# A change to a kernel

A Trainium2 kernel in Tile. Each change is traced through the code before it is run; then its result is given, and at the end why.

## The inputs

From the reference program:

~~~python
D_MODEL = 1024
BATCH = 1
SEQ = 512
DEPTH = 1
D_CONV = 1024
CONV_K = 31
D_RNN = 1280
LRU_HEADS = 16
LRU_BLOCK = D_RNN // LRU_HEADS
LRU_CONV_K = 4
LRU_C = 8.0
D_FF = ((int(math.ceil(8 * D_MODEL / 3)) + 255) // 256) * 256
IN_SPLITS = (2 * D_CONV, D_RNN, D_RNN, D_MODEL, D_MODEL)
D_IN = sum(IN_SPLITS)
EPS = 1e-6
kernel_name = "hybrid_conformer_conv_rglru_gated_block"
_drawn_inputs = setup_inputs
def setup_inputs(seed: int = 0) -> dict:
    key = jax.random.key(seed)
    ks = jax.random.split(key, 32)
    f32 = jnp.float32
    L = DEPTH
    def nrm(k, shape, fan_in, scale=1.0):
        return jax.random.normal(k, shape, f32) * (scale * fan_in ** -0.5)
    def small(k, shape, s=0.02):
        return jax.random.normal(k, shape, f32) * s
    x = jax.random.normal(ks[0], (BATCH, SEQ, D_MODEL), f32)
    a0 = jax.random.uniform(ks[16], (L, D_RNN), f32, 0.9, 0.999)
    lru_lambda = jnp.log(a0) - jnp.log1p(-a0)
    return {
        "x": x,
        "norm1_g": 1.0 + small(ks[1], (L, D_MODEL)),
        "w_in": nrm(ks[2], (L, D_MODEL, D_IN), D_MODEL),
        "b_in": small(ks[3], (L, D_IN)),
        "conv_dw_w": nrm(ks[4], (L, CONV_K, D_CONV), CONV_K),
        "conv_dw_b": small(ks[5], (L, D_CONV)),
        "conv_ln_g": 1.0 + small(ks[6], (L, D_CONV)),
        "conv_ln_b": small(ks[7], (L, D_CONV)),
        "conv_w_out": nrm(ks[8], (L, D_CONV, D_MODEL), D_CONV),
        "conv_b_out": small(ks[9], (L, D_MODEL)),
        "lru_conv_w": nrm(ks[10], (L, LRU_CONV_K, D_RNN), LRU_CONV_K),
        "lru_conv_b": small(ks[11], (L, D_RNN)),
        "lru_wa": nrm(ks[12], (L, LRU_HEADS, LRU_BLOCK, LRU_BLOCK), LRU_BLOCK),
        "lru_ba": small(ks[13], (L, D_RNN)),
        "lru_wx": nrm(ks[14], (L, LRU_HEADS, LRU_BLOCK, LRU_BLOCK), LRU_BLOCK),
        "lru_bx": small(ks[15], (L, D_RNN)),
        "lru_lambda": lru_lambda,
        "lru_w_out": nrm(ks[17], (L, D_RNN, D_MODEL), D_RNN),
        "w_mix_out": nrm(ks[18], (L, D_MODEL, D_MODEL), D_MODEL),
        "norm2_g": 1.0 + small(ks[19], (L, D_MODEL)),
        "ffn_w1": nrm(ks[20], (L, D_MODEL, D_FF), D_MODEL),
        "ffn_w3": nrm(ks[21], (L, D_MODEL, D_FF), D_MODEL),
        "ffn_w2": nrm(ks[22], (L, D_FF, D_MODEL), D_FF),
        "norm_f_g": 1.0 + small(ks[23], (D_MODEL,)),
    }
def setup_inputs(seed=0):
    import zlib
    import numpy as np
    out = dict(_drawn_inputs(seed))
    spreads = {}
    factors = {'norm1_g': 5.179,
     'b_in': 2.971,
     'conv_dw_b': 16.362,
     'conv_ln_g': 40.078,
     'conv_ln_b': 42.212,
     'conv_b_out': 30.379,
     'lru_conv_b': 11.073,
     'lru_ba': 41.321,
     'lru_bx': 35.742,
     'norm2_g': 16.303,
     'norm_f_g': 24.489}
    for name, (base, spread) in spreads.items():
        noise = np.random.default_rng([zlib.crc32(name.encode()), seed]).standard_normal(out[name].shape)
        drawn = base * np.exp(spread * noise) if base else spread * noise
        out[name] = __import__('jax').numpy.asarray(drawn.astype(out[name].dtype))
    for name, factor in factors.items():
        out[name] = (out[name] * factor).astype(out[name].dtype)
    return out
~~~

## The kernel

This version passes the check below. Parts that the changes do not touch are left out, as marked.

~~~python
from contextlib import ExitStack
import concourse.bass as bass
import concourse.tile as tile
from concourse import mybir
from concourse.masks import make_identity
from concourse._compat import with_exitstack
F32 = mybir.dt.float32
F32R = mybir.dt.float32r
AF = mybir.ActivationFunctionType
ALU = mybir.AluOpType
P = 128
T = 512
D = 1024
DC = 1024
DR = 1280
DF = 2816
KC = 31
KL = 4
EPS = 1e-6
LRU_C = 8.0
NH, HB = 16, 80
NT = T // P
ND = D // P
NR = DR // P
NF = DF // P
SLOTS, SHORT, GATES = 59, 5, 6
RAW = 4
HL = 5
AHEAD = 4
WARM = 14
FEW, MANY = 32, 112
LAG = 12
STARTED = ((0, 2, 4), (5, 7, 9, 10))
BEGUN = tuple(k for ks in STARTED for k in ks)
ADDED = tuple(k for k in BEGUN if k)
WIDE = tuple(range(1, 11))
APART = (("b21", 9), ("b21", 10))
SUMS_FROM, SUMS_AHEAD = 7, 3
GATES_AT = 6
SEED_AT = 4
LATE_FIRST, LATE_AHEAD = 4, 2
SUMS_AT, SUMS_STEP, SUMS_LAG, STORE_LAG = 4, 3, 2, 4
ROWS = [
    ("norm1_g", 8), ("lru_lambda", 10), ("b_in", 52), ("lru_ba", 10), ("lru_bx", 10),
    ("conv_dw_b", 8), ("conv_ln_g", 8), ("conv_ln_b", 8), ("conv_b_out", 8), ("lru_conv_b", 10),
    ("norm2_g", 8), ("lru_conv_w", 40), ("conv_dw_w", 248),
]
N_FIRST = 5
def gate_pieces():
    out = []
    for j in range(5):
        lo, hi = P * j, P * (j + 1)
        heads = range(lo // HB, (hi - 1) // HB + 1)
        main, runs, blocks, at = [], [], [], 0
        for h in heads:
            c0, c1 = max(lo, HB * h), min(hi, HB * (h + 1))
            main.append((c0 - lo, c1 - c0, c0 - lo, c1 - c0, h, c0 - HB * h, c0 - HB * h))
            for r0, r1 in ((HB * h, c0), (c1, HB * (h + 1))):
                if r1 > r0:
                    assert r0 // P == (r1 - 1) // P
                    runs.append((at, r1 - r0, r0 // P, r0 % P))
                    blocks.append((at, r1 - r0, c0 - lo, c1 - c0, h, r0 - HB * h, c0 - HB * h))
                    at += r1 - r0
        assert at == (112 if j % 2 else FEW)
        out.append((main, runs, blocks))
    return out
@with_exitstack
def tile_block(ctx, tc, a, out):
    nc = tc.nc
    pool = lambda name, bufs, **k: ctx.enter_context(tc.tile_pool(name=name, bufs=bufs, **k))
    consts = pool("consts", 1)
    raws = pool("raws", RAW)
    hls = pool("hls", HL)
    wsums = pool("wsums", 2)
    psum = pool("psum", 6, space=bass.MemoryType.PSUM)
    psum2 = pool("psum2", 2, space=bass.MemoryType.PSUM)
    def tiles(tag, bufs):
        p_ = pool(tag, bufs)
        return lambda name, dtype=F32: p_.tile([P, T], dtype, tag=tag, name=name)
    longt, shortt, gatet = tiles("long", SLOTS), tiles("short", SHORT), tiles("gate", GATES)
    def pairt(name, dtype=F32R):
        return longt(f"{name}h", dtype), longt(f"{name}l", dtype)
    def bank(name):
        return psum.tile([P, T], F32, tag="mm", name=name)
    def bank2(name):
        return psum2.tile([P, T], F32, tag="cv", name=name)
    vec, act, pe, pool_e = nc.vector, nc.scalar, nc.tensor, nc.gpsimd
    newest = {}
    def sub(eng, o, x, y):
        return eng.tensor_tensor(out=o, in0=x, in1=y, op=ALU.subtract)
    def split_to(h, l, full, eng, copy=act.copy):
        copy(h, full)
        if eng is vec and "tie" in newest:
            with tc.issue_after(newest["tie"]):
                last = sub(eng, l, full, h.bitcast(F32))
        else:
            last = sub(eng, l, full, h.bitcast(F32))
        if eng is pool_e:
            newest["sub"] = last.ins
        return h, l, last
    def split(name, full, eng, p_=None, copy=act.copy):
        p_ = p_ or pairt(name)
        return split_to(*p_, full, eng, copy)[:2]
    chunks = []
    held = {}
    emitted = [0]
    def wchunk(key, src, kt, cols, where="hl", lo=pool_e, after=None):
        chunks.append((key, src, kt, cols, where, lo, after))
    class Later:
        def tensor_tensor(self, **operands):
            self.operands = operands
    class InHalves:
        def tensor_tensor(self, out, in0, in1, op):
            for cs in (slice(0, T), slice(T, 2 * T)):
                last = pool_e.tensor_tensor(out=out[:, cs], in0=in0[:, cs], in1=in1[:, cs], op=op)
            return last
    def emit_chunk(copy=act.copy, lo_by=None):
        if emitted[0] == GATES_AT:
            load_gates()
        key, src, kt, cols, where, lo, after = chunks[emitted[0]]
# ... lines 121 to 125 left out
        else:
            raw = raws.tile([P, 1024], F32, tag="raw", name=f"raw_{key}")
# ... lines 128 to 140 left out
        elif where != "long":
            hl = hls.tile([P, 2, 1024], F32R, tag="hl", name=f"hl_{key}")
# ... lines 143 to 151 left out
    def emit_to(n, copy=act.copy, lo_by=None):
        while emitted[0] < min(len(chunks), n):
            emit_chunk(copy, lo_by)
    def weights(key, ahead=AHEAD):
        i = next(i for i, c in enumerate(chunks) if c[0] == key)
        emit_to(i + 1 + ahead)
        return held.pop(key)
    w_in = a["w_in"][0].rearrange("(k p) n -> p k n", p=P)
    def w_in_chunk(m):
        wchunk(f"in{m}", w_in[:, :, m * P : (m + 1) * P], ND, P)
    GLU, RX, RG, GA, GB = 0, 16, 26, 36, 44
    pieces = gate_pieces()
    dram = ctx.enter_context(tc.tile_pool(name="dram", bufs=1, space=bass.MemoryType.DRAM))
    both = dram.tile([DR, 2 * HB], F32, tag="both", name="both")
    gate_rows = both.rearrange("r (g n) -> r g n", g=2)
    def load_gates():
      with tc.issue_after(newest["load"]):
        for gi, name in enumerate(("lru_wa", "lru_wx")):
            nc.sync.dma_start(gate_rows[:, gi, :], a[name][0].rearrange("h r n -> (h r) n"))
# ... lines 171 to 173 left out
        def load(raw):
            pool_e.memset(raw[:, :512], 0.0)
            v = gate_view(raw[:, :512])
            for ei, blk in ((0, main), (1, blocks)):
                for r, nr, c, ncol, h, hr, hc in blk:
                    at_ = HB * (h + 8 * (j // 5)) + hr
                    nc.sync.dma_start(v[r : r + nr, :, ei, c : c + ncol], gate_rows[at_ : at_ + nr, :, hc : hc + ncol])
        def below(rv, h):
            if j % 5 % 2 == 0:
                x, y_ = (gate_view(v)[:, :, 1, :] for v in (rv, h))
                vec.tensor_copy(y_[FEW : 2 * FEW], x[:FEW])
                sub(pool_e, y_[2 * FEW : 3 * FEW], x[:FEW], y_[:FEW].bitcast(F32))
        wchunk(f"gate{j}", load, 1, 512, after=below)
    ORDER = """u0 u1 rx0 rx1 gb0 rx2 u2 g0 rx3 gb1 g1 u3 rx4 g2 gb2 r0 r1 u4 g3 rx5 rg0 g4 rx6 rg1 r2 r3 u5 g5 rx7
        gb3 rg2 rx8 g6 rg3 u6 r4 r5 g7 rx9 gb4 rg4 u7 g8 r6 r7 rg5 gb5 g9 rg6 gb6 r8 r9 rg7 gb7 ga0 rg8 ga1 rg9
        ga2 ga3 ga4 ga5 ga6 ga7""".split()
    ORDER = [(t.rstrip("0123456789"), int(t.lstrip("abcdefghijklmnopqrstuvwxyz"))) for t in ORDER]
# ... lines 191 to 200 left out
        for hf in range(2):
# ... lines 202 to 205 left out
    class Quartered:
        def __init__(self, name, w, kh, lo, parts=()):
# ... lines 208 to 210 left out
            self.sums = [dram.tile([P, len(kept) * T], F32, tag=f"{name}s_{k}", name=f"{name}s_{k}") for k in range(kh)]
            self.at = {}
            def quarter(n, k):
                if n[0] == "t":
                    return self.sums_at(n, k)
                i, h = int(n[1]) - 1, int(n[2]) - 1
                return w[:, k + kh * i, h * T : (h + 1) * T]
            def chunk(key, of):
                def load(raw_t):
                    for i, q in enumerate(of):
                        nc.sync.dma_start(raw_t[:, i * T : (i + 1) * T], quarter(*q))
                for i, q in enumerate(of):
                    self.at[q] = (f"{name}{key}", i)
                wchunk(f"{name}{key}", load, len(of), T, lo=lo)
# ... lines 225 to 231 left out
        def sums_at(self, n, k, c0=0, c1=T):
            at = T * [n_ for n_ in ("t2", "t1", "t4", "t3") if n_ not in self.parts].index(n)
            return self.sums[k][:, at + c0 : at + c1]
        def order(self):
            return [j for k in range(self.kh) for j in (k, k + self.kh)]
        def get(self, k, *names, ahead=AHEAD):
            out = []
            for n in names:
                if n in self.parts:
                    out.append(self.parts[n][k])
                    continue
                key, i = self.at[n, k]
                if key not in self.loaded:
                    self.loaded[key] = weights(key, ahead)
                h, l = self.loaded[key]
                out.append((h[:, i, :], l[:, i, :]))
            return out
        loaded = {}
        def make_sums(self, k):
            q = [raws.tile([P, 1024], F32, tag="raw", name=f"{self.name}ws{k}_{i}") for i in range(2)]
# ... lines 252 to 266 left out
    KF = NF // 2
    def f_quarter(n, k, w_, c0, c1):
        c, j = 4 * (int(n[1]) - 1), k + KF * (int(n[2]) - 1)
        return w_[:, c + c0 : c + c1, j * P : (j + 1) * P]
    f_raw = {}
    def f_load(n, k, raw=None):
        if raw is None:
            p_, tag = (wsums, "wsum") if n in ("b12", "b22") else (raws, "raw")
            raw = p_.tile([P, 1024], F32, tag=tag, name=f"raw_f{n}_{k}")
        for i, w_ in enumerate((w1, w3)):
            nc.sync.dma_start(raw[:, i * T : (i + 1) * T].rearrange("p (k n) -> p k n", k=4), f_quarter(n, k, w_, 0, 4))
        f_raw[n, k] = raw
    def f_sum(n, k):
        o, x = {"t1": ("b12", "b11"), "t2": ("b12", "b22"), "t3": ("b11", "t2"), "t4": ("b21", "t2")}[n]
        q, y = f_raw[o, k], f_raw[x, k]
        if n == "t3":
            sub(vec, q, y, q)
        elif n == "t4" and k in ADDED:
            pool_e.dma_start(out=q, in_=y, accum_op=ALU.add)
        else:
            vec.tensor_tensor(out=q, in0=q, in1=y, op=ALU.add)
        f_raw[n, k] = q
    def f_chunk(n, k):
        again = k in BEGUN
# ... lines 291 to 304 left out
        def after(rv, h):
            if n == "t1":
                f_sum("t2", k)
                f_sum("t3", k)
            if n == ("t1" if k in ADDED else "b22") and again:
                f_sum("t4", k)
            elif n == "b21" and not again:
                f_sum("t4", k)
# ... lines 313 to 317 left out
    F_PAIRS = list(range(KF))
    F_ORDER = []
    for k, before in zip(F_PAIRS, [None] + F_PAIRS):
# ... lines 321 to 327 left out
    def make_out_sums():
# ... lines 329 to 331 left out
        while todo or sums_due:
# ... lines 333 to 335 left out
            if todo and n >= SUMS_AT and (n - SUMS_AT) % SUMS_STEP == 0:
                k, c = todo.pop(0)
                raw = wsums.tile([P, 1024], F32, tag="wsum", name=f"ows{k}_{c}")
# ... lines 339 to 344 left out
                def sums(raw=raw, k=k, c=c):
                    q11, q12, q21, q22 = (raw[:, 256 * m : 256 * m + 256] for m in range(4))
                    with tc.issue_after(newest["sub"]):
                        sub(pool_e, q22, q22, q12)
                        sub(pool_e, q12, q12, q11)
                        pool_e.tensor_tensor(out=q11, in0=q22, in1=q11, op=ALU.add)
                        sub(pool_e, q21, q21, q11)
                def store(raw=raw, k=k, c=c):
                    with tc.issue_after(newest["load"]):
                        nc.sync.dma_start(
                            outq.sums[k][:, :].rearrange("p (m n) -> p m n", m=4)[:, :, c : c + 256],
                            raw.rearrange("p (m n) -> p m n", m=4),
                        )
# ... lines 358 to 361 left out
    x2_kept = [[dram.tile([P, T], F32, tag=f"x2k{t}{h}", name=f"x2k{t}{h}") for h in range(2)] for t in range(NT)]
    n_rows = sum(n for _, n in ROWS)
    n_first = sum(n for _, n in ROWS[:N_FIRST])
    par = consts.tile([P, n_rows], F32, name="par")
    starts = (0, ROWS[0][1], n_first)
    def row_at(c):
        b = sum(c >= s_ for s_ in starts) - 1
        return b + (c - starts[b]) // P, (c - starts[b]) % P
    at, col, parts = 0, {}, []
# ... lines 371 to 381 left out
    def load_rows(i):
        lo, m, src = parts[i]
        b, r = row_at(lo)
        nc.sync.dma_start(rowt[b][r : r + m, :P], src)
    x_nat = a["x"].rearrange("b (t p) d -> p (b t) d", p=P)
    x_rows = [wsums.tile([P, 2 * T], F32, tag="wsum", name=f"x{t}") for t in range(2)]
    xt = [[v[:, h * T : (h + 1) * T] for h in range(2)] for v in x_rows]
    xt += [[longt(f"x{t}{h}") for h in range(2)] for t in range(2, NT)]
    def load_x(t):
        if t < len(x_rows):
            nc.sync.dma_start(x_rows[t], x_nat[:, t, :])
            return
        for h in range(2):
            nc.sync.dma_start(xt[t][h], x_nat[:, t, h * T : (h + 1) * T])
    eps_t = consts.tile([P, 1], F32, name="eps_t")
    vec.memset(eps_t, EPS)
    warm = consts.tile([P, 1], F32, name="warm")
    act.activation(warm, eps_t, AF.Sqrt)
    ident = consts.tile([P, P], F32, name="ident")
    make_identity(nc, ident)
    ones = consts.tile([P, P], F32, name="ones")
    vec.memset(ones, 1.0)
    onesr = consts.tile([P, P], F32R, name="onesr")
    act.copy(onesr, ones)
    wp = bank2("warm")
    for _ in range(WARM):
# ... lines 408 to 411 left out
    load_rows(first[0])
    def rows_turned(c0, c1, now=True):
        pt = bank2(f"par_ps{c0}")
        for c in range(c0, c1, P):
            m = min(P, c1 - c)
            pe.transpose(pt[:, c - c0 : c - c0 + m], rowt[row_at(c)[0]][:m, :P], ident[:m, :m])
        if now:
            vec.tensor_copy(par[:, c0:c1], pt[:, : c1 - c0])
        return pt
    def pc(name, i):
        return par[:, col[name] + i : col[name] + i + 1]
    def mm3(ps, ws, xs, lo_behind=0):
        n = 3 * len(ws)
        i = 0
        three = [((wh, xh), (wh, xl), (wl, xh)) for (wh, wl), (xh, xl) in zip(ws, xs)]
        if lo_behind:
            his, los = [q[:2] for q in three], [q[2:] for q in three]
            three = [q for k in range(len(ws) + lo_behind) for q in his[k : k + 1] + los[max(0, k - lo_behind) : max(0, k - lo_behind + 1)]]
        for l, r in (q for qs in three for q in qs):
            pe.matmul(ps, l, r, start=i == 0, stop=i == n - 1)
            i += 1
    def w_tiles(key, kt, ahead=AHEAD):
        h, l = weights(key, ahead)
        return [(h[:, k, :], l[:, k, :]) for k in range(kt)]
    stats = consts.tile([P, 3 * NT, 3], F32, name="stats")
    n_stats = [0]
    def rstd_begin(half, junk):
        i = n_stats[0]
        n_stats[0] += 1
        ss, r = stats[:, i, :2], stats[:, i, 2:3]
        act.activation(junk, half, AF.Square, accum_out=ss[:, 0:1])
        vec.tensor_scalar(out=ss[:, 0:1], in0=ss[:, 0:1], scalar1=1.0 / D, scalar2=EPS, op0=ALU.mult, op1=ALU.add)
        return ss, r
    def rstd_end(begun, half, junk):
        ss, r = begun
        act.activation(junk, half, AF.Square, accum_out=ss[:, 1:2])
        act.activation(r, ss[:, 1:2], AF.Sqrt, scale=1.0 / D, bias=ss[:, 0:1])
        vec.reciprocal(r, r)
        return r
    held_banks = {}
    def turn(ps, rows, hf, t, c):
        src = rows[2 * hf + t][c // 4][:, (c % 4) * P : (c % 4 + 1) * P]
        pe.transpose(ps[:, t * P : (t + 1) * P], src, ident)
    def turn_half(name, rows, gname, dest, hf, bk, some=range(ND), full=None):
        cs = slice(hf * 256, hf * 256 + 256)
        for c in some:
            if c in held_banks:
                ps = held_banks.pop(c)
                turn(ps, rows, hf, 1, c)
            else:
                ps = bk[c % len(bk)](f"{name}{hf}{c}")
                for t in range(2):
                    turn(ps, rows, hf, t, c)
            g = pc(gname, c)
            h, l = (v[:, cs] for v in dest[c])
            if full:
                f = full[c][:, cs]
                newest["half"] = act.activation(f, ps[:, :256], AF.Copy, scale=g).ins
                _, _, last = split_to(h, l, f, vec)
                continue
            if c == 0 and hf == 1:
                vec.tensor_scalar(out=h, in0=ps[:, :256], scalar1=g, scalar2=None, op0=ALU.mult)
            else:
                act.activation(h, ps[:, :256], AF.Copy, scale=g)
            last = vec.scalar_tensor_tensor(out=l, in0=ps[:, :256], scalar=g, in1=h.bitcast(F32), op0=ALU.mult, op1=ALU.subtract)
        return last.ins
    def parts_of(pair_tiles, cs=slice(0, T)):
        return [(h[:, cs], l[:, cs]) for h, l in pair_tiles]
    h1p = [pairt(f"h1{c}") for c in range(ND)]
    def norm1_begin(t):
        junk = [shortt(f"n1j{t}{h}") for h in range(2)]
        return rstd_begin(xt[t][0], junk[0]), junk
    def norm1_sums(t):
        ss, r = stats[:, n_stats[0], :2], stats[:, n_stats[0], 2:3]
        n_stats[0] += 1
        junk = [shortt(f"n1j{t}{h}") for h in range(2)]
        act.activation(junk[0], xt[t][0], AF.Square, accum_out=ss[:, 0:1])
        vec.tensor_tensor_reduce(
            out=junk[1], in0=xt[t][1], in1=xt[t][1], scale=1.0 / D, scalar=EPS,
            op0=ALU.mult, op1=ALU.add, accum_out=ss[:, 1:2],
        )
        act.activation(r, ss[:, 0:1], AF.Sqrt, scale=1.0 / D, bias=ss[:, 1:2])
        return r
    def norm1_scaled(t, h, r, eng=vec):
        v = xt[t][h]
        if eng is vec:
            vec.tensor_scalar(out=v, in0=v, scalar1=r, scalar2=None, op0=ALU.mult)
        else:
            act.activation(v, v, AF.Copy, scale=r)
    def norm1_rows(t, between=None, shared=False, begun=None):
        st, junk = begun or norm1_begin(t)
        if between:
# ... lines 504 to 507 left out
        vec.tensor_scalar(out=xt[t][0], in0=xt[t][0], scalar1=r, scalar2=None, op0=ALU.mult)
# ... lines 509 to 515 left out
    HALVES = [slice(0, 256), slice(256, 512)]
    EARLY = 1
    LO_BEHIND = (2, ND)
    EARLY_IN = [(GLU + j + 8 * o) for j in range(EARLY) for o in range(2)]
    early = []
    def early_mm(i, hf):
        m = EARLY_IN[i]
        if hf == 0:
            early.append((m, w_tiles(f"in{m}", ND, 0), bank(f"z{m}")))
        _, ws, ps = early[i]
        mm3(ps[:, HALVES[hf]], ws, parts_of(h1p, HALVES[hf]), LO_BEHIND[i] if hf == 0 else 0)
    c4, c8 = (consts.tile([P, NR], F32, name=n) for n in ("c4", "c8"))
    bh = consts.tile([P, 2, NR], F32, name="bh")
    lru_t = consts.tile([P, 3, NR], F32, name="lru_t")
# ... lines 530 to 533 left out
        vec.tensor_scalar(out=e, in0=lam, scalar1=-1.0, scalar2=None, op0=ALU.mult)
        vec.tensor_tensor(out=ab, in0=lam, in1=e, op=ALU.max)
# ... lines 536 to 538 left out
        vec.tensor_scalar(out=q, in0=ab, scalar1=2.0, scalar2=None, op0=ALU.add)
        vec.reciprocal(q, q)
        vec.tensor_tensor(out=s, in0=q, in1=ab, op=ALU.mult)
        vec.tensor_tensor(out=q, in0=q, in1=s, op=ALU.mult)
        vec.tensor_tensor(out=s2, in0=q, in1=ab, op=ALU.mult)
        n_terms = 9
        vec.tensor_scalar(out=po, in0=s2, scalar1=1.0 / (2 * n_terms - 1), scalar2=None, op0=ALU.mult)
        for k in range(n_terms - 2, 0, -1):
            vec.scalar_tensor_tensor(out=po, in0=po, scalar=1.0 / (2 * k + 1), in1=s2, op0=ALU.add, op1=ALU.mult)
        vec.scalar_tensor_tensor(out=s, in0=po, scalar=1.0, in1=s, op0=ALU.add, op1=ALU.mult)
        vec.tensor_scalar(out=e, in0=e, scalar1=0.0, scalar2=0.5, op0=ALU.max, op1=ALU.mult)
        vec.tensor_tensor(out=cc, in0=e, in1=s, op=ALU.add)
        vec.tensor_scalar(out=c8, in0=cc, scalar1=-LRU_C, scalar2=None, op0=ALU.mult)
        vec.tensor_scalar(out=c4, in0=cc, scalar1=-LRU_C / 2, scalar2=None, op0=ALU.mult)
    ET = mybir.EngineType
    with tc.manual_schedule(engines={ET.PE, ET.Activation, ET.DVE, ET.SP}):
        def turned_first(channels):
            for c in channels:
                held_banks[c] = (bank2 if c == 3 else bank)(f"tx0{c}")
                turn(held_banks[c], xt, 0, 0, c)
# ... lines 559 to 586 left out
        _, ws, ps = early[0]
        for c, (w_, x_) in enumerate(zip(ws, parts_of(h1p, HALVES[1]))):
# ... lines 589 to 597 left out
    h1 = parts_of(h1p)
    def b_in(m):
        return pc("b_in", m)
    ready = {m: ps for m, _, ps in early}
    def in_mm(m):
        if m in ready:
            return ready.pop(m)
        ws = w_tiles(f"in{m}", ND)
        ps = bank(f"z{m}")
        mm3(ps, ws, h1)
        return ps
    u = []
    un = []
    def dw(c, s):
        return pc("conv_dw_w", (KC - 1 - s) * 8 + c)
    def beside():
        tot = None
        for c0 in range(0, 8, 2):
            while len(u) < c0 + 2:
                yield
            cs = (c0, c0 + 1)
            acc = {}
            for c in cs:
                acc[c] = bank2(f"cv{c}")
                act.activation(acc[c], u[c], AF.Identity, scale=dw(c, 0), bias=pc("conv_dw_b", c))
            for s in range(1, KC):
                for c in cs:
                    vec.scalar_tensor_tensor(out=acc[c][:, s:], in0=u[c][:, : T - s], scalar=dw(c, s), in1=acc[c][:, s:], op0=ALU.mult, op1=ALU.add)
                    yield
            for c in cs:
                act.copy(u[c], acc[c])
                yield
        uc = u
        def column_mean(name, tot, scale):
            ps = bank2(f"{name}p")
            for i, v in enumerate(tot):
                pe.matmul(ps, onesr, v, start=i == 0, stop=i == 1)
            act.activation(ps, ps, AF.Copy, scale=scale)
            return ps
        def pause(n):
            for _ in range(n):
                yield
        tot = longt("lnmt")
        vec.tensor_tensor(out=tot, in0=uc[0], in1=uc[1], op=ALU.add)
        for c in range(2, 8):
            yield
            vec.tensor_tensor(out=tot, in0=tot, in1=uc[c], op=ALU.add)
        tot = split("lnms", tot, vec)
        yield from pause(LAG)
        mean = column_mean("lnm", tot, 1.0 / DC)
        yield
        tot = longt("lnvt")
        for c in range(8):
            sub(vec, uc[c], uc[c], mean)
            q = tot if c == 0 else shortt(f"sq{c}")
            act.activation(q, uc[c], AF.Square)
            yield
            if c:
                vec.tensor_tensor(out=tot, in0=tot, in1=q, op=ALU.add)
                yield
        tot = split("lnvs", tot, vec)
        yield from pause(LAG)
        rs = column_mean("lnv", tot, 1.0 / DC)
        act.activation(rs, rs, AF.Sqrt, bias=eps_t)
        vec.reciprocal(rs, rs)
        yield from pause(5)
        for c in range(8):
            vec.tensor_tensor(out=uc[c], in0=uc[c], in1=rs, op=ALU.mult)
            yield
            act.activation(uc[c], uc[c], AF.Silu, scale=pc("conv_ln_g", c), bias=pc("conv_ln_b", c))
            un.append(split(f"un{c}", uc[c], vec))
            yield
    side = beside()
    def run_beside(n):
        for _ in range(n):
            next(side, None)
    def glu(j):
        pv = in_mm(GLU + j)
        run_beside(6 if j > 1 else 0)
        pg = in_mm(GLU + 8 + j)
        sg = shortt(f"sg{j}")
        act.activation(sg, pg, AF.Sigmoid, bias=b_in(GLU + 8 + j))
        uj = longt(f"u{j}")
        vec.scalar_tensor_tensor(out=uj, in0=pv, scalar=b_in(GLU + j), in1=sg, op0=ALU.add, op1=ALU.mult)
        u.append(uj)
        run_beside(6 if j else 0)
    xb, xbp = [], []
    def rx(j):
        ps = in_mm(RX + j)
        act.activation(ps, ps, AF.Identity, bias=b_in(RX + j))
        o = longt(f"xb{j}")
        lw = lambda s: pc("lru_conv_w", (KL - 1 - s) * NR + j)
        act.activation(o, ps, AF.Identity, scale=lw(0), bias=pc("lru_conv_b", j))
# ... lines 691 to 693 left out
        p_ = pairt(f"xb{j}")
# ... lines 695 to 715 left out
    hs = xb
    def gates(j):
# ... lines 718 to 720 left out
        for g in range(2):
# ... lines 722 to 730 left out
            for k, (l, r) in enumerate(mms):
                pe.matmul(ps, l, r, start=k == 0, stop=k == len(mms) - 1)
            banks.append(ps)
        r_, i_ = banks
        th = gatet(f"th{j}")
        act.activation(th, r_, AF.Tanh, scale=0.5, bias=bh[:, 0, j : j + 1])
        act.activation(i_, i_, AF.Tanh, scale=0.5, bias=bh[:, 1, j : j + 1])
        A = gatet(f"ea{j}")
        act.activation(A, th, AF.Exp, scale=c8[:, j : j + 1], bias=c8[:, j : j + 1])
        act.activation(r_, th, AF.Tanh, scale=c4[:, j : j + 1], bias=c4[:, j : j + 1])
        vec.scalar_tensor_tensor(out=r_, in0=A, scalar=1.0, in1=r_, op0=ALU.add, op1=ALU.mult)
        vec.scalar_tensor_tensor(out=xb[j], in0=i_, scalar=1.0, in1=xb[j], op0=ALU.add, op1=ALU.mult)
        vec.tensor_scalar(out=A, in0=r_, scalar1=1.0, scalar2=None, op0=ALU.add)
        vec.scalar_tensor_tensor(out=th, in0=A, scalar=1.0, in1=r_, op0=ALU.add, op1=ALU.mult)
        rec[j] = A, th
    rec = {}
    def recur(j):
        A, m2 = rec.pop(j)
        mu = bank(f"mu{j}")
        act.activation(mu, m2, AF.Sqrt, scale=-0.25)
        vec.tensor_tensor(out=mu, in0=xb[j], in1=mu, op=ALU.mult)
        vec.tensor_tensor_scan(xb[j], A, mu, 0.0, op0=ALU.mult, op1=ALU.add)
    sgb, sga = [None] * 8, [None] * 8
    def sig(base, j, dest, name):
        ps = in_mm(base + j)
        dest[j] = longt(f"{name}{j}")
        act.activation(dest[j], ps, AF.Sigmoid, bias=b_in(base + j))
    y = []
    def rg(j):
        ps = in_mm(RG + j)
        act.activation(ps, ps, AF.Gelu_apprx_tanh, bias=b_in(RG + j))
        vec.tensor_tensor(out=ps, in0=hs[j], in1=ps, op=ALU.mult)
        y.append(split(f"y{j}", ps, vec))
    sums_steps = make_out_sums()
    for kind, j in ORDER:
# ... lines 766 to 786 left out
        ps = bank(f"yb{j}")
        mm3(ps, ws, y)
        vec.tensor_tensor(out=sgb[j], in0=ps, in1=sgb[j], op=ALU.mult)
# ... lines 790 to 795 left out
    for _ in sums_steps:
        pass
    add = lambda o, x, y: vec.tensor_tensor(out=o, in0=x, in1=y, op=ALU.add)
    LO, HI = HALVES
    class Sevenfold:
        def __init__(self, q):
            self.q, self.uv, self.ops, self.rest = q, {}, {}, {}
            self.name, self.kh = q.name, q.kh
        def tile(self, j, make):
            k, i = j % self.kh, j // self.kh
            if i == 0:
                self.uv[k] = longt(f"{self.name}u{k}"), longt(f"{self.name}v{k}")
            for dst, cs in zip(self.uv[k], HALVES):
                make(cs, dst[:, HALVES[i]])
            if i and self.name != "o":
                self.pair(k)
# ... lines 812 to 824 left out
        def others(self, k):
            if k in self.rest:
                return
            ua, va = self.uv[k]
            e = (gatet if self.name == "o" and k < GATES else longt)(f"{self.name}e{k}")
            sub(vec, e[:, HI], ua[:, LO], va[:, LO])
            sub(vec, va[:, LO], va[:, HI], e[:, HI])
            sub(vec, e[:, LO], ua[:, HI], va[:, LO])
            self.rest[k] = e, va
        def product(self, banks, i, x_, w_, start, stop, again=False):
            (xh, xl), (wh, wl) = x_, w_
            ts = slice(i * P, (i + 1) * P)
            for n, (l_, r_) in enumerate(((xh, wh), (xh, wl), (xl, wh))):
                pe.matmul(banks[i], l_[:, ts], r_, start=start and n == 0, stop=stop and n == 2, skip_group_check=again)
        def run(self, sums, begun, end):
            n, kh, get = self.name, self.kh, self.q.get
            quarter = lambda p_, cs: tuple(v[:, cs] for v in p_)
            plus = lambda t, h, b_: add(sums[t][h], b_, sums[t][h])
            late = {}
            def split_late(ks):
                for k in ks:
                    if k < kh and k not in late:
                        self.others(k)
                        e, va = self.rest[k]
                        late[k] = split(f"{n}eb{k}", e, vec), split(f"{n}vb{k}", va, vec)
            r1, r2, r5 = ([bank(f"{n}{r}{i}") for i in range(2)] for r in ("r1", "r2", "r5"))
            for k in range(kh):
                for kk in range(min(kh, k + 1 + SUMS_AHEAD)):
                    self.pair(kk)
                wb21, wb11, wt1 = get(k, "b21", "b11", "t1")
                u_, sp = self.ops[k]
                todo = [(r1, quarter(u_, LO), wb11), (r2, quarter(u_, HI), wb21), (r5, (sp[:, LO], sp[:, HI]), wt1)]
                ends = k == kh - 1
                order = [(r, i) for i in range(2) for r in (0, 1)] + [(2, 0), (2, 1)] if ends else [(r, i) for r in range(3) for i in range(2)]
                for r, i in order:
                    self.product(todo[r][0], i, *todo[r][1:], k == 0, ends)
                    if ends and r == 1:
                        plus(i, 0, r1[i])
                        plus(i, 0, r2[i])
# ... lines 864 to 867 left out
            def second(k, wb22, wt2, wt3):
                split_late(range(k + 1 + LATE_AHEAD))
                e, va = late[k]
                todo = [(r7, quarter(e, HI), wt3), (r1, quarter(va, LO), wt2), (r2, quarter(e, LO), wb22)]
                ends = k == kh - 1
                order = [(r, i) for i in range(2) for r in (1, 2)] + [(0, 0), (0, 1)] if ends else [(r, i) for r in range(3) for i in range(2)]
                for r, i in order:
                    self.product(todo[r][0], i, *todo[r][1:], r != 1 and k == 0, ends, r == 1)
            def third(i, ks, cols=None):
                for dst, cs in cols or [(r1[i], slice(0, T))]:
                    for k in ks:
                        (wh, wl), = get(k, "t4")
                        self.product({i: dst}, i, quarter(late[k][1], HI), (wh[:, cs], wl[:, cs]), False, k == kh - 1, True)
# ... lines 881 to 890 left out
    for n, j in enumerate(mixq.order()):
        ws = w_tiles(f"co{j}", ND)
        ps = bank(f"ya{j}")
        mm3(ps, ws, un)
        o = sga[j]
        vec.scalar_tensor_tensor(out=o, in0=ps, scalar=pc("conv_b_out", j), in1=o, op0=ALU.add, op1=ALU.mult)
        m7.tile(j, lambda cs, dst: add(dst, o[:, cs], yb[j][:, cs]))
        if n == 0:
            mixq.make_sums(3)
    x2 = [[longt(f"x2{t}{h}") for h in range(2)] for t in range(NT)]
    for t in range(NT):
        for h in range(2):
            nc.sync.dma_start(x2[t][h], x_nat[:, t, h * T : (h + 1) * T])
    h2p = []
    for c in range(ND):
        if c < ND // 2:
            both_ = longt(f"h2{c}", F32R)
            h2p.append((both_[:, :256], both_[:, 256:]))
        else:
            h2p.append(pairt(f"h2{c}"))
    h2f = [longt(f"hf{c}") for c in range(ND)]
    xs, turned_banks = [], {}
    def turned_first(q):
        for c0 in (4 * q, 4 * q + 1):
            ps = bank(f"th0{c0}")
            for c, cs in zip((c0, c0 + 2), HALVES):
                turned_banks[c] = ps[:, cs]
                for t in range(2):
                    turn(turned_banks[c], xs, 0, t, c)
        for c in range(4 * q, 4 * q + 4):
            g, ps = pc("norm2_g", c), turned_banks[c]
            h, l = (v[:, LO] for v in h2p[c])
            act.activation(h, ps, AF.Copy, scale=g)
            vec.scalar_tensor_tensor(out=l, in0=ps, scalar=g, in1=h.bitcast(F32), op0=ALU.mult, op1=ALU.subtract)
    def full_first(*channels):
        for c in channels:
            act.activation(h2f[c][:, LO], turned_banks[c], AF.Copy, scale=pc("norm2_g", c))
    def mix_end(second, plus, r1, r2, r7, third):
        sc = [[longt(f"xs{t}{h}") for h in range(2)] for t in range(NT)]
        xs.extend(sc)
        begun = [rstd_begin(x2[t][0], sc[t][0]) for t in range(2)]
        def scaled(t, h):
            r = rstd_end(begun[t], x2[t][h], sc[t][h])
            for i in range(2):
                vec.tensor_scalar(out=sc[t][i], in0=x2[t][i], scalar1=r, scalar2=None, op0=ALU.mult)
                nc.sync.dma_start(x2_kept[t][i][:, :], x2[t][i])
# ... lines 937 to 967 left out
    f_held = {}
    def f_product(ps, k, x_, w_, again=False, ahead=AHEAD, matrices=range(2)):
        if 0 in matrices:
            f_held[w_, k] = weights(f"f{w_}_{k}", ahead)
        apart = (w_, k) in APART
        for i in matrices:
            h, l = f_held[w_, k][i] if apart else f_held[w_, k]
            for c, (xh, xl) in enumerate(x_):
                for m, (lw, rx_) in enumerate(((h, xh), (h, xl), (l, xh))):
                    pe.matmul(
                        ps[:, HALVES[i]], lw[:, 4 * i * (not apart) + c, :], rx_, start=not (again or i or c or m),
                        stop=bool(i and c == 3 and m == 2), skip_group_check=True,
                    )
    def f_wide(banks, k, x_, both_, w_, again=False):
        h, l = weights(f"f{w_}_{k}")
        for i, ps in enumerate(banks):
            for c, (xh, _) in enumerate(x_):
                pe.matmul(ps, h[:, 4 * i + c, :], both_[c], start=c == 0 and not again, stop=False, skip_group_check=True)
                pe.matmul(ps[:, LO], l[:, 4 * i + c, :], xh, start=False, stop=c == 3, skip_group_check=True)
    kept, opened = {}, {}
    a11, a12 = (parts_of(h2p[4 * i : 4 * i + 4], HALVES[0]) for i in range(2))
    def begin(k, ahead=AHEAD):
        opened[k] = bank(f"fr_{k}")
        f_product(opened[k], k, a11, "b11", ahead=ahead)
        kept[k] = longt(f"keep{k}")
        newest["kept"] = act.copy(kept[k], opened[k]).ins
        o7.uv[k] = [longt(f"ou{k}"), None]
    def go_on(k, ahead=AHEAD, matrices=range(2)):
        f_product(opened[k], k, a12, "b21", True, ahead, matrices)
    for k in STARTED[0]:
        begin(k, 0)
    go_on(STARTED[0][0], 0)
    emit_to(emitted[0] + 3)
    f_in = {n: [] for n in ("a22", "s1", "s2", "s3", "s4")}
    f_in["a11"], f_in["a12"] = a11, a12
    def turned_last(c):
        ps = (bank2 if c < ND // 2 else bank)(f"th1{c}")
        for t in range(2):
            turn(ps, xs, 1, t, c)
        f = h2f[c][:, HI]
        newest["half"] = act.activation(f, ps[:, :256], AF.Copy, scale=pc("norm2_g", c)).ins
        if c >= ND // 2:
            h, l = (v[:, HI] for v in h2p[c])
            split_to(h, l, f, vec)
    def f_inputs(k):
        a1, a2 = h2f[k], h2f[k + 4]
        g = [longt(f"hs{k}_{i}") for i in range(2)]
        s1, s2, s3, s4 = (v[:, cs] for v in g for cs in HALVES)
        sub(vec, s1, a2[:, HI], a1[:, HI])
        sub(vec, s3, a1[:, LO], a1[:, HI])
        for o, x, y in ((s2, s3, a2[:, HI]), (s4, a2[:, LO], s2)):
            newest["s"] = vec.scalar_tensor_tensor(out=o, in0=x, scalar=-1.0, in1=y, op0=ALU.mult, op1=ALU.subtract).ins
        s12, s34 = [split(f"hs{k}_{i}", v, vec) for i, v in enumerate(g)]
        for n, p_, cs in (
            ("a22", h2p[k + 4], HI), ("s1", s12, LO), ("s2", s12, HI), ("s3", s34, LO), ("s4", s34, HI),
        ):
            f_in[n].append(tuple(v[:, cs] for v in p_))
    with tc.manual_schedule(engines={ET.PE}):
        for q in range(4):
            for c in (q, q + 4):
                turned_last(c)
            go_on(STARTED[0][1 + q // 2], 0, [q % 2])
# ... lines 1030 to 1034 left out
    def f_out(c, dst, sign=1.0):
        s_ = shortt("sl")
        act.activation(s_[:, LO], c[:, LO], AF.Silu, scale=sign)
        vec.scalar_tensor_tensor(out=dst, in0=c[:, HI], scalar=sign, in1=s_[:, LO], op0=ALU.mult, op1=ALU.mult)
    def f_out_first(k):
        f_out(opened[k], o7.uv[k][0][:, LO])
    for k in STARTED[0]:
        with tc.issue_after(newest["half"]):
            f_out_first(k)
    with tc.manual_schedule(engines={ET.PE}):
        for n, k in enumerate(STARTED[1]):
            begin(k, 0)
            with tc.issue_after(newest["kept"]):
                if n < 2:
                    f_inputs(2 + n)
                with tc.issue_after(newest["s"]):
                    emit_to(emitted[0] + 1 + (n == len(STARTED[1]) - 1))
        for n, k in enumerate(STARTED[1]):
            go_on(k, AHEAD - (n > 1))
            if n:
                f_out_first(STARTED[1][n - 1])
    s1_both, s4_both = ([longt(f"{n}b{c}", F32R) for c in range(4)] for n in ("s1", "s4"))
    def side_by_side(both_, parts_):
        for cs, v in zip(HALVES, parts_):
            pool_e.dma_start(both_[:, cs].bitcast(F32), v.bitcast(F32))
    for both_, parts_ in zip(s1_both, f_in["s1"]):
        side_by_side(both_, parts_)
    seven = {}
    def one_tile(name, k, wide):
        o = shortt(f"{name}_{k}")
        for cs, ps in zip(HALVES, wide):
            act.copy(o[:, cs], ps[:, LO])
            add(o[:, cs], ps[:, HI], o[:, cs])
        return o
    def ffn_product(n, k):
        b_ = seven.setdefault(k, {})
        x_ = {"b11": "a11", "b21": "a12", "b22": "s4", "t1": "s1", "t2": "s2", "t3": "s3", "t4": "a22"}[n]
        r = {"b11": "a", "b21": "b", "b22": "a", "t1": "e", "t2": "a", "t3": "c", "t4": "c"}[n]
        if n == "b22" and k in WIDE:
            f_wide(b_["e"], k, f_in[x_], s4_both, n, True)
            sb = one_tile("sb", k, b_["e"])
            add(sb, b_["us"], sb)
            f_out(sb, o7.uv[k][0][:, HI], -1.0)
            return
        if n == "t1" and k:
            wide = b_["e"] = [bank2(f"fe{i}_{k}") for i in range(2)]
            f_wide(wide, k, f_in[x_], s1_both, n)
            b_["se"] = one_tile("se", k, wide)
            return
        if n in ("b11", "t1"):
            b_[r] = (bank2 if r == "e" else bank)(f"f{r}_{k}")
        if n == "t2" and k in BEGUN:
            b_[r] = bank(f"f{r}_{k}")
            with tc.issue_after(newest["kept"]):
                act.copy(b_[r], kept[k])
        ps = b_[r]
        f_product(ps, k, f_in[x_], n, n not in ("b11", "t1"))
        if n == "t2" and k in WIDE:
            b_["us"] = shortt(f"us_{k}")
            act.copy(b_["us"], ps)
            b_["c"] = ps
        elif n in ("b11", "t2"):
            new = b_["b" if n == "b11" else "c"] = bank(f"f{n}_{k}")
            act.copy(new, ps)
            if n == "b11":
                o7.uv[k] = [longt(f"ou{k}"), None]
        elif n == "t1":
            b_["se"] = shortt(f"se_{k}")
            act.copy(b_["se"], ps)
        elif n == "b22":
            add(ps, ps, b_["se"])
        elif n == "t3":
            newest["added"] = add(b_["se"], ps, b_["se"]).ins
        if n not in ("b11", "t1", "t2"):
            i, cs = {"b21": (0, LO), "b22": (0, HI), "t3": (1, HI), "t4": (1, LO)}[n]
            if o7.uv[k][i] is None:
                o7.uv[k][i] = longt(f"ov{k}")
            f_out(b_["se"] if n == "t3" else ps, o7.uv[k][i][:, cs], -1.0 if n in ("b22", "t3") else 1.0)
        if n == "t4" and k >= SUMS_FROM:
            o7.pair(k - SUMS_FROM)
    with tc.manual_schedule(engines={ET.PE}):
        for n, k in F_ORDER:
            ffn_product(n, k)
            if (n, k) == ("t1", 0):
                f_out_first(STARTED[1][-1])
                for both_, parts_ in zip(s4_both, f_in["s4"]):
                    side_by_side(both_, parts_)
    x2 = [[longt(f"x2b{t}{h}") for h in range(2)] for t in range(NT)]
    gf = pairt("gf", F32)
    o_nat = out.rearrange("b (t p) d -> p (b t) d", p=P)
    def loads():
        for t in range(NT):
            for h in range(2):
                nc.sync.dma_start(x2[t][h], x2_kept[t][h][:, :])
        for h in range(2):
            nc.sync.dma_start(gf[h], a["norm_f_g"][h * T : (h + 1) * T].partition_broadcast(P))
    def finish_begin(t):
        o = [longt(f"of{t}{i}") for i in range(2)]
        jk = [bank(f"jk{t}{i}") for i in range(2)]
        begun = rstd_begin(x2[t][1], jk[0])
        vec.tensor_tensor(out=o[1], in0=x2[t][1], in1=gf[1], op=ALU.mult)
        return o, jk[1], begun
    def finish(t, o, jk, begun, first):
        r = rstd_end(begun, first, jk)
        vec.scalar_tensor_tensor(out=o[0], in0=first, scalar=r, in1=gf[0], op0=ALU.mult, op1=ALU.mult)
        vec.tensor_scalar(out=o[1], in0=o[1], scalar1=r, scalar2=None, op0=ALU.mult)
        for i in (0, 1):
            nc.sync.dma_start(o_nat[:, t, i * T : (i + 1) * T], o[i])
# ... lines 1143 to 1159 left out
        for h_, cs in zip(halves, HALVES):
# ... lines 1161 to 1172 left out
        vec.scalar_tensor_tensor(out=ss[:, 0:1], in0=ss[:, 1:2], scalar=1.0 / D, in1=ss[:, 0:1], op0=ALU.mult, op1=ALU.add)
        vec.tensor_tensor(out=o[0][:, LO], in0=halves[0], in1=gf[0][:, LO], op=ALU.mult)
        rstd_end((ss, r), halves[1], jk[:, HI])
        act.activation(o[0][:, LO], o[0][:, LO], AF.Copy, scale=r)
        vec.scalar_tensor_tensor(out=o[0][:, HI], in0=halves[1], scalar=r, in1=gf[0][:, HI], op0=ALU.mult, op1=ALU.mult)
        nc.sync.dma_start(o_nat[:, 3, :T], o[0])
        act.activation(o[1][:, HI], o[1][:, HI], AF.Copy, scale=r)
        vec.tensor_scalar(out=o[1][:, LO], in0=o[1][:, LO], scalar1=r, scalar2=None, op0=ALU.mult)
        nc.sync.dma_start(o_nat[:, 3, T:], o[1])
    o7.run(x2, loads, out_end)
_INS = [
# ... lines 1184 to 1188 left out
_OUTS = [((1, T, D), "float32")]
def kernel(**inputs):
# ... lines 1191 to 1197 left out
    for name in _INS:
        arr = _np.ascontiguousarray(inputs[name])
        arrays[f"in_{name}_dram"] = arr
        args[name] = nc.dram_tensor(f"in_{name}_dram", arr.shape, _mybir.dt.from_np(arr.dtype), kind="ExternalInput").ap()
    outs = [
        nc.dram_tensor(f"out_{i}_dram", shape, _mybir.dt.from_np(_np.dtype(dtype)), kind="ExternalOutput").ap()
        for i, (shape, dtype) in enumerate(_OUTS)
# ... lines 1205 to 1210 left out
~~~

## The check

Each version is built for the chip and then run in the instruction-level simulator with its race detector on. The run must end, and the outputs must be finite and agree with the reference within bounds. A version can fail by a data race, a semaphore race, a deadlock, NaN or inf, wrong values, a read of memory that it has not written, or a refusal by the build. The simulator fills memory that was never written with NaN and refuses most reads of bytes that still belong to an earlier tile. Tile gives a tile its slot at its first write; tiles of one tag take their slots in the order in which the code first writes them, while other ready work may be reordered; a deadlock over slots is found when the kernel is built.

## Change 1, to the kernel above

~~~diff
--- before.py
+++ after.py
@@ -23,7 +23,7 @@
 ND = D // P
 NR = DR // P
 NF = DF // P
-SLOTS, SHORT, GATES = 59, 5, 6
+SLOTS, TWINS, SHORT, GATES = 40, 8, 5, 6
 RAW = 4
 HL = 5
 AHEAD = 4
@@ -33,7 +33,7 @@
 STARTED = ((0, 2, 4), (5, 7, 9, 10))
 BEGUN = tuple(k for ks in STARTED for k in ks)
 ADDED = tuple(k for k in BEGUN if k)
-WIDE = tuple(range(1, 11))
+WIDE = tuple(range(11))
 APART = (("b21", 9), ("b21", 10))
 SUMS_FROM, SUMS_AHEAD = 7, 3
 GATES_AT = 6
@@ -78,6 +78,10 @@
         p_ = pool(tag, bufs)
         return lambda name, dtype=F32: p_.tile([P, T], dtype, tag=tag, name=name)
     longt, shortt, gatet = tiles("long", SLOTS), tiles("short", SHORT), tiles("gate", GATES)
+    twins = pool("twin", TWINS)
+    def twint(name, dtype=F32R):
+        v = twins.tile([P, 2, T], dtype, tag="twin", name=name)
+        return v[:, 0, :], v[:, 1, :], v
     def pairt(name, dtype=F32R):
         return longt(f"{name}h", dtype), longt(f"{name}l", dtype)
     def bank(name):
@@ -477,7 +481,7 @@
         return last.ins
     def parts_of(pair_tiles, cs=slice(0, T)):
         return [(h[:, cs], l[:, cs]) for h, l in pair_tiles]
-    h1p = [pairt(f"h1{c}") for c in range(ND)]
+    h1p = [twint(f"h1{c}")[:2] for c in range(ND)]
     def norm1_begin(t):
         junk = [shortt(f"n1j{t}{h}") for h in range(2)]
         return rstd_begin(xt[t][0], junk[0]), junk
@@ -665,7 +669,7 @@
             vec.tensor_tensor(out=uc[c], in0=uc[c], in1=rs, op=ALU.mult)
             yield
             act.activation(uc[c], uc[c], AF.Silu, scale=pc("conv_ln_g", c), bias=pc("conv_ln_b", c))
-            un.append(split(f"un{c}", uc[c], vec))
+            un.append(split(f"un{c}", uc[c], vec, twint(f"un{c}")[:2]))
             yield
     side = beside()
     def run_beside(n):
@@ -846,7 +850,8 @@
                     if k < kh and k not in late:
                         self.others(k)
                         e, va = self.rest[k]
-                        late[k] = split(f"{n}eb{k}", e, vec), split(f"{n}vb{k}", va, vec)
+                        p_ = twint if n == "mx" else pairt
+                        late[k] = split(None, e, vec, p_(f"{n}eb{k}")[:2]), split(None, va, vec, p_(f"{n}vb{k}")[:2])
             r1, r2, r5 = ([bank(f"{n}{r}{i}") for i in range(2)] for r in ("r1", "r2", "r5"))
             for k in range(kh):
                 for kk in range(min(kh, k + 1 + SUMS_AHEAD)):
@@ -908,7 +913,7 @@
             h2p.append((both_[:, :256], both_[:, 256:]))
         else:
             h2p.append(pairt(f"h2{c}"))
-    h2f = [longt(f"hf{c}") for c in range(ND)]
+    h2f = [(gatet if c < GATES else longt)(f"hf{c}") for c in range(ND)]
     xs, turned_banks = [], {}
     def turned_first(q):
         for c0 in (4 * q, 4 * q + 1):
@@ -982,7 +987,7 @@
         h, l = weights(f"f{w_}_{k}")
         for i, ps in enumerate(banks):
             for c, (xh, _) in enumerate(x_):
-                pe.matmul(ps, h[:, 4 * i + c, :], both_[c], start=c == 0 and not again, stop=False, skip_group_check=True)
+                pe.matmul(ps.rearrange("p (m n) -> p m n", m=2), h[:, 4 * i + c, :], both_[c], start=c == 0 and not again, stop=False, skip_group_check=True)
                 pe.matmul(ps[:, LO], l[:, 4 * i + c, :], xh, start=False, stop=c == 3, skip_group_check=True)
     kept, opened = {}, {}
     a11, a12 = (parts_of(h2p[4 * i : 4 * i + 4], HALVES[0]) for i in range(2))
@@ -998,6 +1003,7 @@
         begin(k, 0)
     go_on(STARTED[0][0], 0)
     emit_to(emitted[0] + 3)
+    f_both = {"t1": [], "b22": []}
     f_in = {n: [] for n in ("a22", "s1", "s2", "s3", "s4")}
     f_in["a11"], f_in["a12"] = a11, a12
     def turned_last(c):
@@ -1017,7 +1023,10 @@
         sub(vec, s3, a1[:, LO], a1[:, HI])
         for o, x, y in ((s2, s3, a2[:, HI]), (s4, a2[:, LO], s2)):
             newest["s"] = vec.scalar_tensor_tensor(out=o, in0=x, scalar=-1.0, in1=y, op0=ALU.mult, op1=ALU.subtract).ins
-        s12, s34 = [split(f"hs{k}_{i}", v, vec) for i, v in enumerate(g)]
+        both_ = [twint(f"hs{k}_{i}") for i in range(2)]
+        s12, s34 = [split(None, v, vec, p_[:2]) for v, p_ in zip(g, both_)]
+        f_both["t1"].append(both_[0][2][:, :, LO])
+        f_both["b22"].append(both_[1][2][:, :, HI])
         for n, p_, cs in (
             ("a22", h2p[k + 4], HI), ("s1", s12, LO), ("s2", s12, HI), ("s3", s34, LO), ("s4", s34, HI),
         ):
@@ -1053,12 +1062,6 @@
             go_on(k, AHEAD - (n > 1))
             if n:
                 f_out_first(STARTED[1][n - 1])
-    s1_both, s4_both = ([longt(f"{n}b{c}", F32R) for c in range(4)] for n in ("s1", "s4"))
-    def side_by_side(both_, parts_):
-        for cs, v in zip(HALVES, parts_):
-            pool_e.dma_start(both_[:, cs].bitcast(F32), v.bitcast(F32))
-    for both_, parts_ in zip(s1_both, f_in["s1"]):
-        side_by_side(both_, parts_)
     seven = {}
     def one_tile(name, k, wide):
         o = shortt(f"{name}_{k}")
@@ -1071,14 +1074,14 @@
         x_ = {"b11": "a11", "b21": "a12", "b22": "s4", "t1": "s1", "t2": "s2", "t3": "s3", "t4": "a22"}[n]
         r = {"b11": "a", "b21": "b", "b22": "a", "t1": "e", "t2": "a", "t3": "c", "t4": "c"}[n]
         if n == "b22" and k in WIDE:
-            f_wide(b_["e"], k, f_in[x_], s4_both, n, True)
+            f_wide(b_["e"], k, f_in[x_], f_both[n], n, True)
             sb = one_tile("sb", k, b_["e"])
             add(sb, b_["us"], sb)
             f_out(sb, o7.uv[k][0][:, HI], -1.0)
             return
-        if n == "t1" and k:
+        if n == "t1" and k in WIDE:
             wide = b_["e"] = [bank2(f"fe{i}_{k}") for i in range(2)]
-            f_wide(wide, k, f_in[x_], s1_both, n)
+            f_wide(wide, k, f_in[x_], f_both[n], n)
             b_["se"] = one_tile("se", k, wide)
             return
         if n in ("b11", "t1"):
@@ -1117,8 +1120,6 @@
             ffn_product(n, k)
             if (n, k) == ("t1", 0):
                 f_out_first(STARTED[1][-1])
-                for both_, parts_ in zip(s4_both, f_in["s4"]):
-                    side_by_side(both_, parts_)
     x2 = [[longt(f"x2b{t}{h}") for h in range(2)] for t in range(NT)]
     gf = pairt("gf", F32)
     o_nat = out.rearrange("b (t p) d -> p (b t) d", p=P)
~~~

### Trace

1. The hunks in order.
 - Constants: the `long` tag goes from 59 slots to 40; a `twin` tag of 8 slots is added; `WIDE` gains k = 0.
 - `twint`: new pool, tile `[P, 2, T]`, returning two `[P, T]` views and the tile.
 - `h1p`, `un`, the "mx" `late` pairs and the split pairs in `f_inputs` move from `long` to `twin`.
 - `h2f[0..5]` move from `long` to `gate`.
 - `f_wide`: the wide matmul output is viewed `[P, 2, 256]`.
 - `f_both` holds strided views of the twins. `s1_both`, `s4_both` and `side_by_side` (DMAs on the Pool queue) are removed.
 - `ffn_product`: "t1" takes the wide path for `k in WIDE`, which now includes 0.

2. Space. Before: 59 × 2 KiB = 118 KiB per partition. After: 40 × 2 + 8 × 4 = 112 KiB. Other pools keep their sizes, so the total shrinks.

3. Are the Python values legal? `split(None, v, vec, p_[:2])` passes a 2-tuple, so `p_ or pairt(name)` takes it and `None` is never formatted. `pairt(...)[:2]` is the same tuple. The views take `v[:, cs]` and `h.bitcast(F32)`, as slices of tiles already do elsewhere. `f_both` is defined before the printed `f_inputs` and its calls.

4. New operands in `f_wide`. `both_[c]` is `twin[:, :, LO]`: partition, then 2 × 256 float32r elements, step 512 between the two runs. Output: `ps.rearrange("p (m n) -> p m n", m=2)`, 512 fp32, one bank. Column m = 0 receives h·xh, m = 1 receives h·xl. The second matmul adds l·xh into `ps[:, LO]`, and `one_tile` adds LO and HI. These are the sums the old copies gave. For "t1", s1 = `s12[LO]` with twin index 0, LO; for "b22", s4 = `s34[HI]` with index 1, HI. `f_both[n]` matches both. The PSUM page of the Trainium skill says `first_mm` clears the whole bank over the quadrants written. Here `start` is set only at c = 0 of "t1", on a matmul that writes all 512 columns, so later ones accumulate.

5. What waits leave with the removed DMAs? They copied s1 and s4 into other tiles; their consumers were the wide matmuls alone. Those now read bytes written by `copy(h, full)` on ScalarE and `sub(...)` on VectorE, both through the same twin tile. Tile tracks the read of both halves. No byte in the view lacks a writer: `split` fills all 512 columns of h and l.

6. k = 0 on the wide path. "t1": two `bank2` tiles, then `se_0`. "t2": k = 0 is in `BEGUN`, so the bank is seeded by `act.copy(b_[r], kept[k])` and accumulated on. Is that seed sound? k = 2, 4, 5 take the same statement, but that alone proves little. The bank's bits depend on its earlier users: matmul tiles set them on all 512 columns. The "t2" code for k = 0 is unchanged up to `f_product`, so nothing new arises. After it, `us_0` copies ps and "c" stays ps, so "t3" and "t4" accumulate onto t2's result in the same bank.
 "b22": e holds t1 + b22, and `add(sb, b_["us"], sb)` gives t1 + b22 + kept + t2, equal to the old `add(ps, ps, b_["se"])`. The order t1, t2, b22 was already needed by the old k = 0 code, since it accumulated b22 on t2's bank and added `se`. Short slots: se, us, sb and an sl make four, within 5. The `cv` tag has exactly the 2 banks.

7. Twin generations: h1 (8), un (8), mx late (4 k × 2 = 8), hs (4 × 2 = 8), against 8 slots. Each generation needs the one before released.
 - un after h1: h1 is last read by the `ga7` matmuls in `ORDER`. `beside` may reach `un` earlier in the code (its pacing is partly left out). The un write then waits; does `ga7` need anything behind it? Its bank, weights and `sga` slot do not read un. Long slots need counting: step 8.
 - mx late after un: the last un read is the eighth `co` product, coded before `m7` runs. No cycle.
 - hs after mx: the mx products read `late`, all coded before `f_inputs`.

8. Long slots at the end of `ORDER`, with u unable to leave because un waits: y 20, sgb 8, u 8 = 36, leaving 4 for sga0..3. sga4..7 wait while their products sit in 4 of the 6 `mm` banks. That is enough: the ga4..7 matmuls run, h1 is released, un is written and u leaves. If `lnvs` stood behind sga4 in code order, the yb products would still run in the other 2 banks and release y's 20. Before rg9: 18 + 1 + 8 + 2 + 8 = 37, plus 2 fits in 40. Tight, yet no cycle in the printed lines.

9. `gate` tag. The th/A tiles are gone by mix_end. `h2f[0..5]` take the 6 slots and are last read in `f_inputs`. The o7 `e` tiles for k < 6 come afterwards and read nothing h2f awaits. Closed by `sub(vec, s1, a2[:, HI], a1[:, HI])` and its neighbours being the last readers.

10. Long slots in mix and FFN. Compared with the old 59, hs (16), the both tiles (8) and six hf have left, so the 40 serve a smaller set. In mix: x2 8, sc 8, h2p 12, hf 2, keep 3 is 33. Late FFN at k = 10: uv 22, h2p[4..7] 8, and three sets from `o7.pair` (whose body is left out; about 3 longs each by `u_, sp`) make 39. The fourth set waits only for h2p, which the t4 products release.

11. Long slots in `o7.run`, where formerly all 59 were free. uv 22, x2 8, gf 2 = 32. Splitting ahead: k, k+1 hold 4 each instead of 2, so 26, and k+2 transiently 29 or 30; with x2 and gf, 40. An initial run of `LATE_FIRST` = 4 could want more than 40 for a moment. At the end: vb 22 + x2 8 + gf 2 + up to 8 `of` = 40, and earlier rows leave by their store. The call place of `loads` and the first one of `split_late` are left out; the sums land on the limit without a printed cycle.

12. Weighing. Values, initialisation and legality close. The only open risk is a slot deadlock in o7 (step 11) or at the end of `ORDER` (step 8), neither of which closes a cycle in what is visible. The riskiest new access is the strided `both_[c]` read, closed by the two writes in `split_to` to that same tile. The forecast is a pass, with a build-time deadlock as the likeliest alternative.

Verdict before the run: it passes the check (chance of passing: 76 in 100).

### Result

The version deadlocked.

~~~text
DeadlockException: Deadlock detected!
Tile sga3_2887 (needed by I-2888, InstActivation from kernel.py::761) is waiting for a slot of tag 'long' of pool 'long' (bufs=40); all of that tag's slots are held by lnmt_2853, sga0_2670, sga1_2756, sga2_2845, sgb0_683, sgb1_940, sgb2_1177, sgb3_1755, sgb4_2155, sgb5_2414, sgb6_2531, sgb7_2628, u0_457, u1_533, u2_818, u3_1055, u4_1278, u5_1629, u6_2020, u7_2282, y0h_1403, y0l_1404, y1h_1535, y1l_1536, y2h_1799, y2l_1800, y3h_1939, y3l_1940, y4h_2198, y4l_2199, y5h_2371, y5l_2372, y6h_2488, y6l_2489, y7h_2587, y7l_2588, y8h_2715, y8l_2716, y9h_2802, y9l_2803.
Tile raw_fb22_0_4732 (needed by I-4733, InstDMACopy from kernel.py::281) is waiting for a slot of tag 'wsum' of pool 'wsums' (bufs=2); all of that tag's slots are held by ows10_256_3317, raw_fb12_0_4729.
Tile raw_lo7_0_3381 (needed by I-3382, InstDMACopy from kernel.py::138) is waiting for a slot of tag 'raw' of pool 'raws' (bufs=4); all of that tag's slots are held by mxws0_0_3253, mxws0_1_3254, mxws1_0_3363, mxws1_1_3364.
If the tiles on a line above must be live at the same time, raise bufs= for their tag or give some of them another tag.
  line 1207, in kernel: with _tile.TileContext(nc) as tc:
~~~

## Trying a fix

The message's first line gives the 40 `long` holders: y 20, sgb 8, u 8, sga0..2 and `lnmt`; `sga3` waits. Step 8 counted neither `lnmt` nor the pair of `split("lnms", tot, vec)`, and let the yb products free y. They need `lo7`, whose `raw_lo7_0` waits on four `mxws` tiles; those likely wait on work behind the blocked chain. y, sgb, u, eight sga and the pair make 46, 47 with `lnmt`. The line that sets it off is `SLOTS, TWINS ... = 40, 8`. This repair lets gates, means and `un` advance with all of y live. The `gate` slots stand free once `r9` has run, before `ga0`: six sga fit there, leaving 41. Slots 41 to 43 cost 6 KiB: 43 × 2 + 8 × 4 = 118 KiB, the old total.

~~~diff
--- before.py
+++ after.py
@@ -24,5 +24,5 @@
 NR = DR // P
 NF = DF // P
-SLOTS, TWINS, SHORT, GATES = 40, 8, 5, 6
+SLOTS, TWINS, SHORT, GATES = 43, 8, 5, 6
 RAW = 4
 HL = 5
@@ -758,5 +758,5 @@
     def sig(base, j, dest, name):
         ps = in_mm(base + j)
-        dest[j] = longt(f"{name}{j}")
+        dest[j] = (gatet if name == "sga" and j < GATES else longt)(f"{name}{j}")
         act.activation(dest[j], ps, AF.Sigmoid, bias=b_in(base + j))
     y = []
~~~

With y, sgb and u all live, sga6, sga7, `lnvt` and the `lnvs` pair reach 41 of 43, so the chain no longer needs y released. `ga7` can run, free h1 and admit `un`. The gate-held sga tiles are last read by `m7.tile`, before `h2f` wants those slots. Space equals the old total. The three slots also ease the limit of step 11. A further slot cycle in left-out FFN or output lines is the main risk. Chance of passing: 77 in 100.

The patched version passed the check.

The run confirms that `SLOTS` = 43 with `sga0`..`sga5` in `gate` slots cures the slot shortage; it was not run on a chip. Neither hunk was run alone, so neither is proven necessary. That `r9` frees the `gate` slots, that the last yb product needs `lo7`, and what the `mxws` tiles wait on, were read into left-out lines. Given up are 3 of the 19 `long` slots saved, and the first `sga` tiles may now wait for gate tiles.

## Why change 1 failed

Tiles of one tag are first written in code order, as the check's description says, so no later `long` tile can pass one that waits. A request may wait as long as some holder of the tag can leave without a further tile of that tag; otherwise the tag needs slots for the tiles held, for those that a holder still needs before it can leave, and for the requests that stand ahead of those in code order.

Before the change h1 took 16 of the 59 longs, which left 43 at this point, and gave back 16 more once the `ga7` products had run. The change moved h1 to `twin` but left only 40.

On a chip. The build stops while the instructions are being ordered, so no program exists and nothing reaches a chip.

The trace in hindsight. Step 8 went wrong. It counted "y 20, sgb 8, u 8 = 36, leaving 4 for sga0..3" without the tiles of the mean, which must exist before any u tile can leave. The bank count falls with it: with `sga3` waiting too, the waiting products would hold five of the six `mm` banks and leave one, not 2.

The step did consider a reduction tile standing behind an `sga`, then dismissed it with "the yb products would still run in the other 2 banks and release y's 20". That assumed the weights for all eight products would arrive, which the message refutes.

A printed difference would have raised the alarm: 59 − 16 for h1 is 43, so 40 is a cut while h1 lives.

Step 10's claim that the 40 "serve a smaller set" looked only at mix and FFN. Step 11's possible peak above 40 fits the 43 of the patched version. The value and operand checks in steps 3 to 6 are borne out by its pass.

To carry over. When tiles move to a new tag and the old tag's `bufs` shrinks, subtract the moved tiles that were live at each phase from the old count, and compare the remainder with the new count. A smaller new count is a warning, not yet a deadlock: see whether some holder can still leave. Include the short-lived tiles that the holders need before they can leave.
